# A change to a kernel

A Trainium2 kernel in Tile. Each change is traced through the code before it is run; then its result is given, and at the end why.

## The inputs

From the reference program:

~~~python
D_MODEL = 1024
BATCH = 1
SEQ = 1024
DEPTH = 2
GRID_W = 64
ROPE_THETA = 10000.0
EPS = 1e-6
NEG_INF = -1e30
Q_BLOCK = 128
MLA_HEADS = 4
MLA_Q_RANK = 192
MLA_KV_RANK = 128
MLA_NOPE_DIM = 64
MLA_ROPE_DIM = 32
MLA_V_DIM = 64
DIFF_HEADS = 4
DIFF_QK_DIM = 32
DIFF_V_DIM = 64
SWA_Q_HEADS = 4
SWA_KV_HEADS = 2
SWA_GROUP = SWA_Q_HEADS // SWA_KV_HEADS
SWA_HEAD_DIM = 64
WINDOW = 128
SWA_BLOCK = 128
NA_HEADS = 4
NA_HEAD_DIM = 64
NA_ROWS_MAX = 8
NA_COLS = 16
D_FF = 4 * D_MODEL
A_OUT = MLA_HEADS * MLA_V_DIM
B_OUT = DIFF_HEADS * DIFF_V_DIM
C_OUT = SWA_Q_HEADS * SWA_HEAD_DIM
D_OUT = NA_HEADS * NA_HEAD_DIM
MIX_WIDTH = A_OUT + B_OUT + C_OUT + D_OUT
IN_COLS = sum(IN_SPLIT_WIDTHS)
kernel_name = 'hybrid_parallel_head_group_encoder'
_drawn_inputs = setup_inputs
def setup_inputs(seed: int = 0) -> dict:
    key = jax.random.key(seed)
    ks = jax.random.split(key, 24)
    f32 = jnp.float32
    L = DEPTH
    def nrm(k, shape, scale):
        return jax.random.normal(k, shape, f32) * scale
    def gain(k, shape):
        return 1.0 + 0.05 * jax.random.normal(k, shape, f32)
    return {
        'x': nrm(ks[0], (BATCH, SEQ, D_MODEL), 1.0),
        'norm1_g': gain(ks[1], (L, D_MODEL)),
        'w_in': nrm(ks[2], (L, D_MODEL, IN_COLS), D_MODEL ** -0.5),
        'mla_q_norm_g': gain(ks[3], (L, MLA_Q_RANK)),
        'mla_w_uq': nrm(ks[4], (L, MLA_Q_RANK, MLA_HEADS * (MLA_NOPE_DIM + MLA_ROPE_DIM)), MLA_Q_RANK ** -0.5),
        'mla_kv_norm_g': gain(ks[5], (L, MLA_KV_RANK)),
        'mla_w_uk': nrm(ks[6], (L, MLA_KV_RANK, MLA_HEADS * MLA_NOPE_DIM), MLA_KV_RANK ** -0.5),
        'mla_w_uv': nrm(ks[7], (L, MLA_KV_RANK, MLA_HEADS * MLA_V_DIM), MLA_KV_RANK ** -0.5),
        'diff_lambda_q1': nrm(ks[8], (L, DIFF_QK_DIM), 0.1),
        'diff_lambda_k1': nrm(ks[9], (L, DIFF_QK_DIM), 0.1),
        'diff_lambda_q2': nrm(ks[10], (L, DIFF_QK_DIM), 0.1),
        'diff_lambda_k2': nrm(ks[11], (L, DIFF_QK_DIM), 0.1),
        'diff_subln_g': gain(ks[12], (L, DIFF_V_DIM)),
        'swa_sinks': nrm(ks[13], (L, SWA_Q_HEADS), 0.5),
        'na_rpb': nrm(ks[14], (L, NA_HEADS, 2 * NA_ROWS_MAX - 1, 2 * NA_COLS - 1), 0.1),
        'out_g_mla': gain(ks[15], (L, A_OUT)),
        'out_g_swa': gain(ks[16], (L, C_OUT)),
        'out_g_na': gain(ks[17], (L, D_OUT)),
        'w_out': nrm(ks[18], (L, MIX_WIDTH, D_MODEL), MIX_WIDTH ** -0.5),
        'norm2_g': gain(ks[19], (L, D_MODEL)),
        'w_up': nrm(ks[20], (L, D_MODEL, D_FF), D_MODEL ** -0.5),
        'w_down': nrm(ks[21], (L, D_FF, D_MODEL), D_FF ** -0.5),
        'final_norm_g': gain(ks[22], (D_MODEL,)),
    }
def setup_inputs(seed=0):
    import zlib
    import numpy as np
    out = dict(_drawn_inputs(seed))
    spreads = {}
    factors = {'mla_q_norm_g': 3.214,
     'diff_lambda_q1': 3.061,
     'diff_lambda_k1': 3.862,
     'diff_subln_g': 3.44,
     'swa_sinks': 8.0,
     'out_g_mla': 3.482,
     'out_g_swa': 3.324,
     'out_g_na': 3.584}
    for name, (base, spread) in spreads.items():
        noise = np.random.default_rng([zlib.crc32(name.encode()), seed]).standard_normal(out[name].shape)
        drawn = base * np.exp(spread * noise) if base else spread * noise
        out[name] = __import__('jax').numpy.asarray(drawn.astype(out[name].dtype))
    for name, factor in factors.items():
        out[name] = (out[name] * factor).astype(out[name].dtype)
    return out
~~~

## The kernel

This version passes the check below. Parts that the changes do not touch are left out, as marked.

~~~python
import math
from contextlib import ExitStack, contextmanager
from collections import deque
from itertools import chain
import numpy as np
import concourse.bass as bass
import concourse.tile as tile
from concourse import mybir
F = mybir.dt.float32
R = mybir.dt.float32r
I32 = mybir.dt.int32
AF = mybir.ActivationFunctionType
ALU = mybir.AluOpType
AX = mybir.AxisListType.X
P = 128
S = 1024
DM = 1024
EPS = 1e-6
NEG = -1e30
LAYERS = 2
T_CQ, T_CQR, T_CKV = 0, 1, 2
T_BQ, T_BK, T_BV = (3, 6), (4, 7), (5, 8)
T_DQ, T_DK, T_DV = (9, 12), (10, 13), (11, 14)
# ... lines 24 to 26 left out
    def rope(c0, g, f):
        return c0 + np.arange(P).reshape(g, 2, f).transpose(1, 0, 2).ravel()
# ... lines 29 to 36 left out
def host_constants():
    t = np.arange(S, dtype=np.float32)
    def tables(dim):
        half = dim // 2
        ex = (np.arange(0, dim, 2, dtype=np.float32) / np.float32(dim)).astype(np.float64)
        inv = (1.0 / (10000.0 ** ex).astype(np.float32).astype(np.float64)).astype(np.float32)
        ang = (t[None, :] * inv[:, None]).astype(np.float64)
        row = np.arange(P) % half
        c, s = np.cos(ang).astype(np.float32)[row], np.sin(ang).astype(np.float32)[row]
        s = np.where(np.arange(P)[:, None] < 64, s, -s)
        return np.ascontiguousarray(c), np.ascontiguousarray(s)
    c32, s32 = tables(32)
    c64, s64 = tables(64)
    q, k = np.arange(P)[:, None], np.arange(P)[None, :]
    swa = np.zeros((P, 3, P), np.float32)
    swa[:, 0][k < q] = NEG
    swa[:, 2][k > q] = NEG
    return {"c32": c32, "s32": s32, "c64": c64, "s64": s64, "swa": swa, "ident": np.eye(P, dtype=np.float32)}
def neighbours():
    a = np.arange(P)
    q, k = a[:, None], a[None, :]
    r, c, rk, ck = q // 8, q % 8, k // 8, k % 8
    start = np.clip(r - 4, 0, 8)
    row_ok = (rk >= start) & (rk <= start + 7)
    out = np.full((P, 6, P), -1)
    for slot, ok in enumerate((row_ok & (ck >= c), row_ok, row_ok & (ck < c), row_ok, row_ok, row_ok)):
        at = (rk - r + 7) * 31 + 8 * (slot % 3 - 1) + ck - c + 15
        out[:, slot] = np.where(np.broadcast_to(ok, (P, P)), at, -1)
    return out
def tiles_of(w, k):
    n, rows, cols = w.shape
    return w.reshape(n, rows // (k * P), k, P, cols // P, P).transpose(0, 4, 1, 3, 2, 5)
def layout(i):
    def padded(a, axis):
        z = np.zeros([1 if n == axis else s for n, s in enumerate(a.shape)], a.dtype)
        return np.concatenate([a, z], axis)
    n = LAYERS
# ... lines 74 to 83 left out
    q = np.concatenate([np.stack(cols, 1), np.zeros((n, 3, 64, P), uq.dtype)], 2).reshape(n, 6, P, P)
    kv = [i[w][:, None, :, t * P:(t + 1) * P] for w in ("mla_w_uk", "mla_w_uv") for t in range(2)]
    w = np.concatenate([q] + kv + [np.zeros((n, 2, P, P), uq.dtype)], 1)
    out["w_lat"] = w.reshape(n, 3, 4, P, P).transpose(0, 1, 3, 2, 4)
    rpb = padded(i["na_rpb"].reshape(n, 4, 465), 2)
    rpb[..., 465] = NEG
    out["bias"] = rpb[..., neighbours()]
    col = lambda a: a.reshape(n, -1, P).transpose(2, 0, 1).reshape(P, -1)
    gq = np.concatenate([i["mla_q_norm_g"], np.zeros((n, 64), np.float32)], 1)
    sub = np.concatenate([i["diff_subln_g"]] * 2, 1)
    lam = np.stack([i["diff_lambda_" + s] for s in ("q1", "q2", "k1", "k2")], 1)
    wide = lambda a: np.broadcast_to(a.reshape(1, -1), (P, a.size))
    out["par"] = np.concatenate(
        [col(i["norm1_g"]), col(i["norm2_g"]), i["final_norm_g"].reshape(8, P).T]
        + [col(i["out_g_" + s]) for s in ("mla", "swa", "na")]
        + [col(i["mla_kv_norm_g"]), col(gq), col(sub), wide(i["swa_sinks"])], 1)
    out["lam"] = wide(lam)
    return {k: np.ascontiguousarray(v) for k, v in out.items()}
class Trunk:
    def __init__(self, ctx, tc, d, out):
        self.ctx, self.tc, self.nc, self.d, self.out = ctx, tc, tc.nc, d, out
        self.ahead, self.tails = 4, deque()
        pool = lambda **k: ctx.enter_context(tc.tile_pool(**k))
        self.const = pool(name="const", bufs=1)
        self.xp = pool(name="xp", bufs=8)
        self.big = pool(name="big", bufs=16)
        self.wp = pool(name="wp", bufs=3)
        self.cp = pool(name="cols", bufs=2)
        self.dram = pool(name="dram", bufs=1, space=bass.MemoryType.DRAM)
    def load(self, out, in_):
        self.nc.sync.dma_start(out, in_)
    def store(self, out, in_):
        self.nc.sync.dma_start(out, in_)
    def keep(self, out, in_):
        self.nc.sync.dma_start(out, in_)
    @contextmanager
    def banks(self, **n):
        self.phase = getattr(self, "phase", 0) + 1
        with self.tc.tile_pool(name=f"ps{self.phase}", bufs=1, space=bass.MemoryType.PSUM,
                               reuse_waits="tile") as self.psum:
            self.nbanks = n
            yield
    def bank(self, tag, shape=(P, 512)):
        return self.psum.tile(list(shape), F, tag=tag, bufs=self.nbanks[tag], name=tag)
    def mm_ps(self):
        return self.bank("mm")
    def big_tile(self, dt, name):
        return self.big.tile([P, S], dt, tag="big", name=name)
    def tt(self, out, a, b, op=ALU.mult, eng=None):
        (eng or self.nc.vector).tensor_tensor(out=out, in0=a, in1=b, op=op)
    def split(self, hi, lo, src, scale=None, eng=None):
        nc = self.nc
        if scale is None:
            nc.scalar.activation(hi, src, AF.Copy)
            self.tt(lo, src, hi.bitcast(F), ALU.subtract, eng)
        else:
            nc.scalar.activation(hi, src, AF.Copy, scale=scale)
            nc.vector.scalar_tensor_tensor(
                out=lo, in0=src, scalar=scale, in1=hi.bitcast(F), op0=ALU.mult, op1=ALU.subtract)
    def weights(self, src, pool=None, bufs=3):
        pool = pool or self.wp
        st = self.wp.tile([P, 4, P], F, tag="ws", bufs=2, name="ws")
        self.load(st, src)
        wh = pool.tile([P, 4, P], R, tag="wh", bufs=bufs, name="wh")
        wl = pool.tile([P, 4, P], R, tag="wl", bufs=bufs, name="wl")
        self.split(wh, wl, st, eng=self.nc.gpsimd)
        return [(wh[:, k], wl[:, k]) for k in range(4)]
    def wtile(self, src, **kw):
        return self.weights(src[0], **kw) + self.weights(src[1], **kw)
    def passes(self, ps, w, x, sl, start, stop):
        mm = self.nc.tensor.matmul
        mm(ps, w[0], x[0][:, sl], start=start, stop=False)
        mm(ps, w[0], x[1][:, sl], start=False, stop=False)
        mm(ps, w[1], x[0][:, sl], start=False, stop=stop)
    def product(self, ps, ws, xs, n, start=True, stop=True):
        last = len(ws) - 1
        for k, (w, x) in enumerate(zip(ws, xs)):
            self.passes(ps, w, x, slice(n * 512, n * 512 + 512), start and k == 0, stop and k == last)
    def several(self, srcs, xs, banks, ahead=None):
        for c in range(2):
            ws = ahead if ahead and c == 0 else [self.weights(s[c]) for s in srcs]
            for k in range(4):
                for w, b in zip(ws, banks):
                    for n in range(2):
                        self.passes(b[n], w[k], xs[4 * c + k], slice(n * 512, n * 512 + 512),
                                    c == 0 and k == 0, c == 1 and k == 3)
    def rsqrt_cols(self, ms):
        nc = self.nc
        n = ms.shape[1]
        r = self.cp.tile([P, n], F, tag="rs_r", name="rs_r")
        t = self.cp.tile([P, n], F, tag="rs_t", name="rs_t")
        nc.vector.tensor_scalar(r.bitcast(I32), ms.bitcast(I32), -0.5, 1597463007.0, ALU.mult, ALU.add)
        for _ in range(3):
            nc.vector.scalar_tensor_tensor(out=t, in0=r, scalar=-0.5, in1=r, op0=ALU.mult, op1=ALU.mult)
            self.tt(t, t, ms)
            nc.vector.scalar_tensor_tensor(out=r, in0=t, scalar=1.5, in1=r, op0=ALU.add, op1=ALU.mult)
        return r
    def rstd_cols(self, sq, count, rhs):
        nc = self.nc
        g = rhs.shape[1]
        ps = self.bank("mm", [P, 8 * g])
        for t in range(8):
            nc.tensor.matmul(ps[:, t * g:(t + 1) * g], sq[:, t * P:(t + 1) * P], rhs, start=True, stop=True)
        ms = self.cp.tile([P, 8 * g], F, tag="ms", name="ms")
        nc.vector.tensor_scalar(ms, ps, 1.0 / count, EPS, ALU.mult, ALU.add)
        return self.rsqrt_cols(ms)
    def rows_of(self, col, grid=False):
        n = col.shape[1]
        ps = self.bank("mm", [n, P])
        self.nc.tensor.transpose(ps, col, self.ident)
        sb = self.cp.tile([n, P], F, tag="rows", name="rows")
        self.nc.vector.tensor_copy(sb, ps)
        dr = self.dram.tile([n, P], F, tag="rows", bufs=4, name="drows")
        if grid:
            flat = dr.rearrange("a b -> (a b)").rearrange("(r b c) -> b r c", r=16, b=8)
            self.store(flat, sb.rearrange("b (r c) -> b r c", r=16))
        else:
            self.store(dr, sb)
        return dr
    def spread(self, dst, rows, j=0, g=1):
        src = rows.rearrange("(t g) p -> g t p", g=g)[j]
        n = dst.shape[0]
        self.load(dst.rearrange("p (t q) -> p t q", t=8), src.partition_broadcast(n))
    def spread_here(self, dst, col):
        for half in range(2):
            ps = self.mm_ps()
            for t in range(4):
                c = half * 4 + t
                self.nc.tensor.matmul(ps[:, t * P:(t + 1) * P], col[:, c:c + 1].broadcast_to([P, P]), self.ident,
                                      start=True, stop=True)
            self.nc.vector.tensor_copy(dst[:, half * 512:half * 512 + 512], ps)
    def setup(self):
        nc, d = self.nc, self.d
        tile = lambda shape, name, dt=F: self.const.tile(shape, dt, name=name)
# ... lines 218 to 228 left out
        self.rb = tile([P, S], "rb")
# ... lines 230 to 232 left out
        def take(*shape):
            nonlocal at
            n = math.prod(shape)
            v = par[:, at:at + n]
            at += n
            return v.rearrange("p (l k) -> p l k", l=shape[0]) if len(shape) > 1 else v
        L = LAYERS
        self.g1, self.g2, self.gfin = take(L, 8), take(L, 8), take(8)
        self.gout = {n: take(L, 2) for n in ("mla", "swa", "na")}
        self.gkv, self.gq, gsub, self.sink = take(L), take(L, 2), take(L), take(L, 4)
        lam = self.big_tile(F, "lam").rearrange("p (l f) -> p l f", l=L)[:, :, 0:256]
        self.load(lam[:, :, 0:128], d["lam"].rearrange("p (l f) -> p l f", l=L))
        self.gsub = tile([P, L], "g_sub")
# ... lines 246 to 256 left out
    def squares(self, tiles, pool, tag, bufs):
        acc = None
        for x in tiles:
            s = pool.tile([P, S], F, tag=tag, bufs=bufs, name="sq")
            self.nc.scalar.activation(s, x, AF.Square)
            if acc is None:
                acc = s
            else:
                self.tt(acc, acc, s, ALU.add)
        return acc
    def normed(self, g, tile):
        xs = []
        for k in range(8):
            h, l = tile(f"xh{k}"), tile(f"xl{k}")
            self.split(h, l, self.x[k], scale=g[:, k:k + 1])
            xs.append((h, l))
        return xs
    def attention(self, l):
        nc, tc, d = self.nc, self.tc, self.d
        rb = self.rb
        sbuf = lambda name: tc.tile_pool(name=f"{name}{l}", bufs=1, reuse_waits="tile")
        w_in = lambda t: d["w_in"][l, t]
        dr = lambda shape, name: self.dram.tile(shape, F, tag=name, bufs=1, name=name)
        mix = [None] * 8
        qb, kb, vb = dr([2, 2, 2, 4, 16, S], "qb"), dr([2, 2, 2, 4, 16, S], "kb"), dr([4, P, 8, P], "vb")
        qd, kd, vd = dr([2, 2, P, S], "qd"), dr([2, 2, P, S], "kd"), dr([4, P, 8, P], "vd")
        qc, kc, vc = dr([2, 2, 2, 2, 32, S], "qc"), dr([2, 2, 2, 32, S], "kc"), dr([2, P, 8, P], "vc")
        lat, krd = dr([2, 3, P, S], "lat"), dr([2, 2, 16, S], "krd")
        qa = dr([2, 2, P, S], "qan"), dr([2, 2, 4, 16, S], "qar")
        ka, va = dr([2, 2, P, S], "kan"), dr([4, P, 8, P], "va")
        flat = lambda t: t.rearrange("a h g f s -> a (h g f) s")
        def evacs_b(t):
            return [self.ev_rope(tabs, flat(qb[:, t]), 32 ** -0.5), self.ev_rope(tabs, flat(kb[:, t]), None),
                    self.ev_plain(rb, None, self.to_values(vb[2 * t:2 * t + 2]))]
        def one(t, xs, ev):
            ws = self.wtile(w_in(t))
            for n in range(2):
                ps = self.mm_ps()
                self.product(ps, ws, xs, n)
                ev(n, ps)
        def proj_d():
            for t in range(2):
                one(T_DQ[t], xs, self.ev_grid(rb, self.to_parts(qd[:, t], 0.125)))
                yield True
                one(T_DK[t], xs, self.ev_grid(rb, self.to_parts(kd[:, t])))
                yield True
                one(T_DV[t], xs, self.ev_grid(rb, self.to_values(vd[2 * t:2 * t + 2])))
                yield True
        def proj_c():
            tabs = self.table("64", rb)
            for t in range(2):
                one(T_CQ2[t], xs, self.ev_rope(tabs, flat(qc[:, t]), 0.125))
                yield True
            one(T_CK, xs, self.ev_rope(tabs, flat(kc), None))
            yield True
            one(T_CV, xs, self.ev_plain(rb, None, self.to_values(vc)))
            yield True
        rows = []
        y = {"b": [], "d": [], "c": [], "a": []}
        with sbuf("att") as self.ap:
            with self.banks(mm=2, tr=2, sb=3, pv=1):
                with sbuf("proj") as self.pp:
                    first = [w_in(t) for t in (T_BQ[0], T_BK[0], T_BV[0])]
                    saved = d["x"]
                    if l == 0:
                        self.x = []
                        ahead = []
                        for k in range(8):
                            x = self.xp.tile([P, S], F, tag="x", name=f"x{k}")
                            self.load(x, d["x"][k])
                            self.x.append(x)
                            if k < 3:
                                ahead.append(self.weights(first[k][0]))
                    else:
                        saved = self.dram.tile([8, P, S], F, tag="saved", bufs=1, name="saved")
                        for k in range(8):
                            self.keep(saved[k], self.x[k])
                        ahead = None
                    xs = self.normed(self.g1[:, l], lambda n: self.big_tile(R, n))
                    def wave():
                        return [(self.bank(a), self.bank(b)) for a, b in (("sb", "sb"), ("sb", "tr"), ("tr", "pv"))]
                    banks = wave()
                    acc = self.squares(self.x, self.ap, "p", self.NP)
                    self.several(first, xs, banks, ahead)
                    self.spread_here(rb, self.rstd_cols(acc, DM, self.ones[:, 0:1]))
                    tabs = self.table("32", rb)
                    self.eng = nc.vector
                    for t in range(2):
                        for ev, b in zip(evacs_b(t), banks):
                            for n in range(2):
                                ev(n, b[n])
                        if t == 0:
                            banks = wave()
                            self.several([w_in(t) for t in (T_BQ[1], T_BK[1], T_BV[1])], xs, banks)
                        self.eng = nc.gpsimd
                    fill = chain(self.proj_latent(l, one, xs, rb, tabs, lat, krd, rows), proj_d())
                    self.weave(chain.from_iterable(self.attn_b(l, t, qb, kb, vb, y["b"]) for t in range(2)),
                               fill, self.RB, self.LB)
                    fill = chain(proj_c(), self.latent_up(l, lat, rows, qa, ka, va))
                    self.weave(self.attn_d(l, qd, kd, vd, y["d"]), fill, self.RD, self.LD)
                gout = lambda n: self.gout[n][:, l]
                self.tails.append(self.mix_b(mix, y["b"], self.gsub[:, l:l + 1]))
                self.tails.append(self.mix_group(mix, 4, y["d"], gout("na")))
                self.weave(self.attn_c(l, qc, kc, vc, y["c"]))
                self.tails.append(self.mix_group(mix, 2, y["c"], gout("swa")))
                self.weave(self.attn_a(l, qa, ka, krd, va, y["a"]))
                self.tails.append(self.mix_group(mix, 6, y["a"], gout("mla"), nc.vector))
            with self.banks(mm=8), sbuf("wo") as wo:
                held = deque()
                def rest():
                    ps, ws, n, x = held.popleft()
                    self.product(ps, ws, mix[6:], n, start=False)
                    sl = slice(n * 512, n * 512 + 512)
                    self.tt(x[:, sl], ps, x[:, sl], ALU.add)
                for m in range(8):
                    x = self.xp.tile([P, S], F, tag="x", name=f"x{m}")
                    self.load(x, saved[m])
                    self.x[m] = x
                    ws = self.wtile(d["w_out"][l, m], pool=wo, bufs=5)
                    for n in range(2):
                        self.tick()
                        if len(held) == 7:
                            self.drain()
                            rest()
                        ps = self.mm_ps()
                        self.product(ps, ws[:6], mix[:6], n, stop=False)
                        held.append((ps, ws[6:], n, x))
                while held:
                    rest()
    NP, RB, RD, LB, LD = 6, (2, 1), (3, 1), 100, 100
    def weave(self, main, fill=iter(()), ratio=(1, 0), lead=0):
        due = 0
        while True:
            with self.tc.high_priority(offset=lead):
                if next(main, None) is None:
                    break
            self.tick()
            due += ratio[1]
            while due >= ratio[0]:
                due -= ratio[0]
                next(fill, None)
        for _ in fill:
            pass
    def table(self, name, rb):
        out = []
        for n in "cs":
            t = self.pp.tile([P, S], F, tag="tab" + n, bufs=1, name="tab" + n)
            self.load(t, self.d[n + name])
            self.tt(t, t, rb)
            out.append(t)
        return out
    def part(self):
        return self.pp.tile([P, 512], F, tag="part", bufs=3, name="part")
    def both(self):
        return self.pp.tile([P, 2, 512], R, tag="both", bufs=2, name="both")
    def scaled(self, out, ps, scale, by):
        if scale is None:
            self.tt(out, ps, by)
        else:
            self.nc.vector.scalar_tensor_tensor(out=out, in0=ps, scalar=scale, in1=by, op0=ALU.mult, op1=ALU.mult)
    def emit_parts(self, src, dst, rows=slice(0, P), scale=None):
        b = self.both()
        self.split(b[rows, 0], b[rows, 1], src, scale, self.eng)
        for o, rr in dst:
            self.keep(o, b.bitcast(F)[rr])
    def ev_rope(self, tabs, dst, scale):
        def ev(n, ps):
            sl = slice(n * 512, n * 512 + 512)
            c, s = tabs
            t1, t2 = self.part(), self.part()
            self.scaled(t1, ps, scale, c[:, sl])
            self.scaled(t2[0:64], ps[64:128], scale, s[64:128, sl])
            self.scaled(t2[64:128], ps[0:64], scale, s[0:64, sl])
            self.tt(t1, t1, t2, ALU.add, self.eng)
            self.emit_parts(t1, [(dst[:, :, sl].rearrange("a p s -> p a s"), slice(0, P))])
        return ev
    def ev_plain(self, rb, scale, then):
        def ev(n, ps):
            y = self.part()
            self.scaled(y, ps, scale, rb[:, n * 512:n * 512 + 512])
            then(n, y)
        return ev
    def ev_grid(self, rb, then):
        ys = []
        def ev(n, ps):
            if n == 0:
                ys.extend([self.part(), self.part()])
            order = lambda t, i: t.rearrange("p (r b c) -> p b r c", b=8, c=8)[:, 4 * i:4 * i + 4]
            for i, y in enumerate(ys):
                self.tt(y.rearrange("p (b r c) -> p b r c", b=4, r=16)[:, :, n * 8:(n + 1) * 8],
                        order(ps, i), order(rb[:, n * 512:n * 512 + 512], i))
            if n == 1:
                for i, y in enumerate(ys):
                    then(i, y)
        return ev
    def to_parts(self, dst, scale=None):
        def then(n, y):
            sl = slice(n * 512, n * 512 + 512)
            self.emit_parts(y, [(dst[:, :, sl].rearrange("a p s -> p a s"), slice(0, P))], scale=scale)
        return then
    def to_values(self, dst):
        nc = self.nc
        def then(n, y):
            ps = self.mm_ps()
            for k in range(4):
                nc.tensor.transpose(ps[:, k * P:(k + 1) * P], y[:, k * P:(k + 1) * P], self.ident)
            src = ps.rearrange("p (k h d) -> p h k d", k=4, h=2)
            b = self.both()
            v = b.rearrange("p h (k e) -> p h k e", k=4)
            nc.scalar.activation(v[..., 0:64], src, AF.Copy)
            self.tt(v[..., 64:128], src, v.bitcast(F)[..., 0:64], ALU.subtract)
            self.keep(dst[:, :, n * 4:n * 4 + 4].rearrange("h p k e -> p h (k e)"), b.bitcast(F))
        return then
    def latent_parts(self, y, g, rows, n, dst, squares):
        nc = self.nc
        sl = slice(n * 512, n * 512 + 512)
        sq = self.part()
        nc.scalar.activation(sq[:rows], y[:rows], AF.Square)
        ps = self.bank("mm", [P, 4])
        for t in range(4):
            nc.tensor.matmul(ps[:, t:t + 1], sq[:rows, t * P:(t + 1) * P], self.ones[:rows, 0:1],
                             start=True, stop=True)
        nc.vector.tensor_copy(squares[:, n * 4:n * 4 + 4], ps)
        self.emit_parts(y[:rows], [(dst[:, :rows, sl].rearrange("a p s -> p a s"), slice(0, rows))],
                        slice(0, rows), g[:rows])
    def proj_latent(self, l, one, xs, rb, tabs, lat, krd, rows_out):
        nc = self.nc
        squares = [self.col("sq%d" % i, 8) for i in range(3)]
        for i, t, g in ((0, T_CQ, self.gq[:, l, 0:1]), (2, T_CKV, self.gkv[:, l:l + 1])):
            one(t, xs, self.ev_plain(rb, None, lambda n, y: self.latent_parts(y, g, P, n, lat[:, i], squares[i])))
            yield True
        c, s = tabs
        def ev(n, ps):
# ... lines 490 to 497 left out
            self.emit_parts(y[64:112], [
                (krd[:, 0, :, sl].rearrange("a p s -> p a s"), slice(64, 80)),
                (krd[:, 1, :, sl].rearrange("a p s -> p a s"), slice(96, 112))], slice(64, 112))
            self.latent_parts(y, self.gq[:, l, 1:2], 64, n, lat[:, 1], squares[1])
        one(T_CQR, xs, ev)
        q, k = squares[0], squares[2]
        self.tt(q, q, squares[1], ALU.add)
        for m, count in ((q, 192), (k, 128)):
            nc.vector.tensor_scalar(m, m, 1.0 / count, EPS, ALU.mult, ALU.add)
            rows_out.append(self.rows_of(self.rsqrt_cols(m)))
        yield True
    def latent_up(self, l, lat, rows, qa, ka, va):
        nc, d = self.nc, self.d
        rq, rkv = self.big_tile(F, "rq"), self.big_tile(F, "rkv")
        self.spread(rq, rows[0])
        self.spread(rkv, rows[1])
        parts = []
        for i, r in ((0, P), (1, 64), (2, P)):
            p = []
            for j in range(2):
                t = self.big_tile(R, "latp")
                self.load(t.bitcast(F)[:r], lat[j, i, :r])
                p.append(t[:r])
            parts.append(tuple(p))
        tabs = self.table("32", rq)
        scale = 96 ** -0.5
        (qn, qr), kn = qa, ka
        low = lambda w: (w[0][:64], w[1][:64])
        def two(ws, xs, ev):
            for n in range(2):
                ps = self.mm_ps()
                self.product(ps, ws, xs, n)
                ev(n, ps)
        w0 = self.weights(d["w_lat"][l, 0])
        two([w0[0], low(w0[1])], parts[0:2],
            self.ev_rope(tabs, qr.rearrange("a h g f s -> a (h g f) s"), scale))
        yield True
        plain = lambda r, s, dst: self.ev_plain(r, s, self.to_parts(dst))
        two([w0[2], low(w0[3])], parts[0:2], plain(rq, scale, qn[:, 0]))
        yield True
        w1 = self.weights(d["w_lat"][l, 1])
        two(w1[2:3], parts[2:3], plain(rkv, None, kn[:, 0]))
        yield True
        w2 = self.weights(d["w_lat"][l, 2])
        for t in range(2):
            two(w2[t:t + 1], parts[2:3], self.ev_plain(rkv, None, self.to_values(va[2 * t:2 * t + 2])))
            yield True
        two([w1[0], low(w1[1])], parts[0:2], plain(rq, scale, qn[:, 1]))
        yield True
        two(w1[3:4], parts[2:3], plain(rkv, None, kn[:, 1]))
        yield True
    def stack(self, dt=R):
        return self.xp.tile([P, S], dt, tag="x", name="stack")
    def col(self, tag, n=1):
        return self.cp.tile([P, n], F, tag=tag, bufs=4, name=tag)
    def pv_out(self, pv, y, j, half, grid=False):
        t = self.ap.tile([P, 512], R, tag="ptl", bufs=3, name="pvt").bitcast(F)[0:64]
        self.nc.scalar.activation(t, pv[64:128], AF.Copy)
        a, b, o = pv[0:64], t, y[j * 64:(j + 1) * 64]
        if grid:
            a, b = (v.rearrange("p (b r c) -> p b r c", b=4, r=16) for v in (a, b))
            o = o.rearrange("p (r b c) -> p b r c", b=8, c=8)[:, 4 * half:4 * half + 4]
        else:
            o = o[:, half * 512:half * 512 + 512]
        self.tt(o, a, b, ALU.add)
    def denominators(self, z, dst, grid=False):
        r = self.col("rz", 8)
        self.nc.vector.reciprocal(r, z)
        rows = self.rows_of(r, grid)
        yield
        self.spread(dst, rows)
        yield
    def times(self, y, rz, eng=None):
        self.tt(y, y, rz, eng=eng or self.nc.gpsimd)
        yield
    def tick(self):
        while self.tails:
            if next(self.tails[0], self) is not self:
                return
            self.tails.popleft()
    def drain(self):
        while self.tails:
            self.tick()
    def rz_tile(self):
        return self.ap.tile([P, S], F, tag="rz", bufs=2, name="rz")
    def ypair(self):
        return self.ap.tile([P, S], F, tag="y", bufs=2, name="y")
    def ptile(self):
        return self.ap.tile([P, S], F, tag="p", bufs=self.NP, name="p")
    def vtile(self, src):
        v = self.ap.tile([P, 8, P], R, tag="v", bufs=2, name="v")
        self.load(v.bitcast(F), src)
        return v
    def transposed(self, w):
        return [self.ap.tile([P, 512], R, tag=n, bufs=3, name=n)[:, :w] for n in ("pth", "ptl")]
    def softmax(self, passes, qt, z):
        nm, p = self.col("nm", 2), self.ptile()
        for n in range(2):
            ps = self.bank("sb")
            sl = slice(n * 512, n * 512 + 512)
            for i, (q, k) in enumerate(passes):
                self.nc.tensor.matmul(ps, q[:, qt * P:(qt + 1) * P], k[:, sl],
                                      start=i == 0, stop=i == len(passes) - 1)
            self.nc.vector.tensor_tensor_reduce(
                out=p[:, sl], in0=ps, in1=self.zero.bitcast(F), scale=-1.0,
                scalar=nm[:, 0:1] if n else 3e38, op0=ALU.add, op1=ALU.min, accum_out=nm[:, n:n + 1])
        self.nc.scalar.activation(p, p, AF.Exp, bias=nm[:, 1:2], scale=-1.0, accum_out=z)
        return p
    def dense(self, heads):
        nc = self.nc
        ready = []
        def product(job, j, h, lo):
            probs, g, v, y, half, done = job
            if g % 2 == 0 and j == 0:
                self.pv = self.bank("pv")
            out = self.pv[:, (g % 2) * 256:(g % 2) * 256 + 256]
            for k in range(2):
                kt = j * 2 + k
                sl = slice(k * 256, k * 256 + 256)
                nc.tensor.matmul(out, v[:, kt], h[:, sl], start=kt == 0, stop=False)
                nc.tensor.matmul(out, v[:, kt], lo[:, sl], start=False, stop=kt == 7)
            if j == 3:
                if g % 2:
                    self.pv_out(self.pv, y, half, g // 2)
                if g == 3:
                    done()
        def step(job, j):
            t = self.bank("tr")
            for k in range(2):
                for i, p in enumerate(job[0]):
                    nc.tensor.transpose(t[:, k * 256 + i * P:k * 256 + (i + 1) * P],
                                        p[:, (j * 2 + k) * P:(j * 2 + k + 1) * P], self.ident)
            h, lo = self.transposed(512)
            self.split(h, lo, t)
            ready.append((job, j, h, lo))
            if len(ready) > 1:
                product(*ready.pop(0))
        job = None
        for head in heads:
            tile_probs, *rest = head()
            for g in range(4):
                probs = []
                for i in range(2):
                    probs.append(tile_probs(g * 2 + i))
                    if job:
                        step(job, 2 * i)
                        step(job, 2 * i + 1)
                job = (probs, g, *rest)
                yield True
        for j in range(4):
            step(job, j)
        product(*ready.pop(0))
        yield True
    def attn_b(self, l, t, qb, kb, vb, out):
        nc = self.nc
        pair = {}
        def head(h2):
            if h2 == 0:
                pair["y"], pair["rz"] = self.ypair(), self.rz_tile()
            y, rz = pair["y"], pair["rz"]
            qk = []
            for c in range(2):
                g = h2 * 2 + c
                q, k = self.stack(), self.stack()
                qf, kf = q.bitcast(F), k.bitcast(F)
                for i, (a, b) in enumerate(((0, 0), (0, 1), (1, 0))):
                    self.load(qf[i * 32:(i + 1) * 32], qb[a, t, :, g])
                    self.load(kf[i * 32:(i + 1) * 32], kb[b, t, :, g])
                qk.append([(q[0:96], k[0:96])])
            v = self.vtile(vb[2 * t + h2])
            z = [self.col("z0", 8), self.col("z1", 8)]
            def probs(qt):
                ps = []
                for c in range(2):
                    ps.append(self.softmax(qk[c], qt, z[c][:, qt:qt + 1]))
                c = self.col("cb")
                nc.vector.reciprocal(c, z[1][:, qt:qt + 1])
                nc.vector.tensor_scalar(c, c, z[0][:, qt:qt + 1], self.nlam[:, l:l + 1], ALU.mult, ALU.mult)
                nc.scalar.activation(ps[1], ps[1], AF.Copy, scale=c)
                self.tt(ps[0], ps[0], ps[1], ALU.add, nc.gpsimd)
                return ps[0]
            def done():
                self.tails.append(self.denominators(z[0], rz[h2 * 64:(h2 + 1) * 64]))
            return probs, v, y, h2, done
        yield from self.dense([lambda h2=h2: head(h2) for h2 in range(2)])
        self.tails.append(self.sub_norm(pair["y"], pair["rz"], out))
    def sub_norm(self, y, rz, out):
        nc = self.nc
        self.tt(y, y, rz, eng=nc.gpsimd)
        yield
        sq = self.rz_tile()
        nc.scalar.activation(sq, y, AF.Square)
        r = self.rstd_cols(sq, 64, self.pairs)
        yield
        r = self.rows_of(r)
        yield
        rb = self.rz_tile()
        for h2 in range(2):
            self.spread(rb[h2 * 64:(h2 + 1) * 64], r, h2, 2)
        yield
        self.tt(y, y, rb, eng=nc.gpsimd)
        kept = self.dram.tile([P, S], F, tag="yb", bufs=2, name="yb")
        self.keep(kept, y)
        out.append(kept)
        yield
    def attn_a(self, l, qa, kn, krd, va, ys):
        qn, qr = qa
        out = []
        def head(h):
            t, h2 = divmod(h, 2)
            if h2 == 0:
                out.append((self.ypair(), self.rz_tile()))
            y, rz = out[t]
            tl = []
            for nope, rope in (((qn[0, t], qr[0, :, h])), (kn[0, t], krd[0]),
                               (qn[1, t], qr[1, :, h]), (kn[1, t], krd[1])):
                s = self.stack()
                self.load(s.bitcast(F)[0:64], nope[h2 * 64:(h2 + 1) * 64])
                self.load(s.bitcast(F)[64:96], rope)
                tl.append(s[0:96])
            qh, kh, ql, kl = tl
            passes = [(qh, kh), (qh, kl), (ql, kh)]
            v = self.vtile(va[h])
            z = self.col("za", 8)
            def probs(qt):
                return self.softmax(passes, qt, z[:, qt:qt + 1])
            def done():
                self.tails.append(self.denominators(z, rz[h2 * 64:(h2 + 1) * 64]))
                if h2:
                    self.tails.append(self.times(y, rz, self.nc.vector))
            return probs, v, y, h2, done
        yield from self.dense([lambda h=h: head(h) for h in range(4)])
        ys += [y for y, _ in out]
    def banded(self, qs, qhi, kk, kl, v, y, j, finish, grid=False):
        nc = self.nc
        mm = nc.tensor.matmul
        tiles, pair = {}, {}
        def score(i):
            if i % 2 == 0:
                pair["p"] = self.ptile()
            at = i % 2 * 512
            lo, hi = max(i - 1, 0), min(i + 1, 7)
            ks = slice(lo * P, (hi + 1) * P)
            s0, w = at + (lo - i + 1) * P, (hi - lo + 1) * P
            ps = self.bank("sb")[:, :w]
            mm(ps, qs[:, i * P:(i + 1) * P], kk[:, ks], start=True, stop=False)
            mm(ps, qhi[:, i * P:(i + 1) * P], kl[:, ks], start=False, stop=True)
            tiles[i] = pair["p"][:, at:at + 384]
            finish(ps, pair["p"][:, s0:s0 + w], i)
        def parts(kb):
            t = self.bank("tr")
            i0, i1 = max(kb - 1, 0), min(kb + 1, 7)
            for i in range(i0, i1 + 1):
                nc.tensor.transpose(t[:, (i - i0) * P:(i - i0 + 1) * P],
                                    tiles[i][:, (kb - i + 1) * P:(kb - i + 2) * P], self.ident)
            w = (i1 - i0 + 1) * P
            h, l = self.transposed(w)
            self.split(h, l, t[:, :w])
            return h, l, i0, i1
        def apply(pv, half, kb, part):
            h, l, i0, i1 = part
            q0, q1 = max(i0, half * 4), min(i1, half * 4 + 3) + 1
            src = slice((q0 - i0) * P, (q1 - i0) * P)
            dst = pv[:, (q0 - half * 4) * P:(q1 - half * 4) * P]
            mm(dst, v[:, kb], h[:, src], start=False, stop=False)
            mm(dst, v[:, kb], l[:, src], start=False, stop=kb == 4 + 3 * half)
        for i in range(self.ahead):
            score(i)
        yield True
        pv = self.zeroed()
        held = []
        for kb in range(8):
            if kb + self.ahead < 8:
                score(kb + self.ahead)
            part = parts(kb)
            if kb in (3, 4):
                held.append(part)
            if kb <= 4:
                apply(pv, 0, kb, part)
            else:
                apply(pv, 1, kb, part)
            if kb == 4:
                self.pv_out(pv, y, j, 0, grid)
                pv = self.zeroed()
                for i, p in enumerate(held):
                    apply(pv, 1, 3 + i, p)
            yield True
        self.pv_out(pv, y, j, 1, grid)
    def zeroed(self):
        pv = self.bank("pv")
        self.nc.tensor.matmul(pv, self.zero[:, 0:P], self.zero, start=True, stop=False)
        return pv
    def attn_d(self, l, qd, kd, vd, ys):
        nc = self.nc
        for t in range(2):
            y, rz = self.ypair(), self.rz_tile()
            kl = self.stack()
            self.load(kl.bitcast(F), kd[1, t])
            for h2 in range(2):
                h = 2 * t + h2
                bias = self.ap.tile([P, 6, P], F, tag="bias", bufs=1, name="bias")
                self.load(bias, self.d["bias"][l, h])
                kk, qs = self.stack(), self.stack()
                rows = slice(h2 * 64, (h2 + 1) * 64)
                for i in range(2):
                    self.load(kk.bitcast(F)[i * 64:(i + 1) * 64], kd[0, t, rows])
                    self.load(qs.bitcast(F)[i * 64:(i + 1) * 64], qd[i ^ h2, t, rows])
                v = self.vtile(vd[h])
                z = self.col("z0", 8)
                def finish(ps, p, i):
                    b0 = {0: 4, 7: 3}.get(i, 0)
                    w = ps.shape[1]
                    nm = self.col("nb")
                    nc.vector.tensor_tensor_reduce(
                        out=p, in0=ps, in1=bias[:, b0:b0 + w // P].rearrange("p a b -> p (a b)"),
                        scale=-1.0, scalar=3e38, op0=ALU.add, op1=ALU.min, accum_out=nm)
                    nc.scalar.activation(p, p, AF.Exp, bias=nm, scale=-1.0, accum_out=z[:, i:i + 1])
                yield from self.banded(qs, qs[rows], kk, kl[rows], v, y, h2, finish, True)
                self.tails.append(self.denominators(z, rz[h2 * 64:(h2 + 1) * 64], True))
            self.tails.append(self.times(y, rz))
            ys.append(y)
    def attn_c(self, l, qc, kc, vc, ys):
        nc = self.nc
        mask = self.ap.tile([P, 6, P], F, tag="bias", bufs=1, name="mask")[:, 0:3]
        self.load(mask, self.d["swa"])
        for kv in range(2):
            kk, kl = self.stack(), self.stack()
            for i in range(2):
                self.load(kk.bitcast(F)[i * 64:(i + 1) * 64], kc[0, :, kv])
            self.load(kl.bitcast(F)[0:64], kc[1, :, kv])
            v = self.vtile(vc[kv])
            y, rz = self.big_tile(F, "yc"), self.rz_tile()
            for g in range(2):
                h = kv * 2 + g
                qs = self.stack()
                for i in range(2):
                    self.load(qs.bitcast(F)[i * 64:(i + 1) * 64], qc[i, kv, :, g])
                z, es = self.col("z0", 8), self.col("z1", 8)
                sink = self.sink[:, l, h:h + 1]
                def finish(ps, p, i):
                    w = ps.shape[1]
                    s0 = 1 if i == 0 else 0
                    m, nm = self.col("mx"), self.col("nb")
                    nc.vector.tensor_tensor_reduce(
                        out=p, in0=ps, in1=mask[:, s0:s0 + w // P].rearrange("p a b -> p (a b)"),
                        scale=1.0, scalar=-3e38, op0=ALU.add, op1=ALU.max, accum_out=m)
                    nc.vector.tensor_scalar(nm, m, sink, -1.0, ALU.max, ALU.mult)
                    nc.scalar.activation(p, p, AF.Exp, bias=nm, accum_out=z[:, i:i + 1])
                    nc.scalar.activation(es[:, i:i + 1], sink, AF.Exp, bias=nm)
                yield from self.banded(qs, qs[0:64], kk, kl[0:64], v, y, g, finish)
                self.tt(z, z, es, ALU.add)
                self.tails.append(self.denominators(z, rz[g * 64:(g + 1) * 64]))
            self.tails.append(self.times(y, rz))
            ys.append(y)
    def mixed(self, y, g):
        h, l = self.big_tile(R, "mixh"), self.big_tile(R, "mixl")
        self.split(h, l, y, scale=g)
        return h, l
    def mix_b(self, mix, ys, g):
        for t, y in enumerate(ys):
            yt = self.rz_tile()
            self.load(yt, y)
            yield
            mix[t] = self.mixed(yt, g)
            yield
    def mix_group(self, mix, k0, ys, g, eng=None):
        acc = self.squares(ys, self.ap, "rz", 2)
        yield
        r = self.rstd_cols(acc, 256, self.ones[:, 0:1])
        yield
        r = self.rows_of(r)
        yield
        rb = self.rz_tile()
        self.spread(rb, r)
        yield
        for t, y in enumerate(ys):
            self.tt(y, y, rb, eng=eng or self.nc.gpsimd)
            yield
        for t, y in enumerate(ys):
            mix[k0 + t] = self.mixed(y, g[:, t:t + 1])
            yield
    def mlp(self, l):
        nc, tc, d = self.nc, self.tc, self.d
        rb = self.rb
        with self.banks(mm=8), tc.tile_pool(name=f"mlp{l}", bufs=1, reuse_waits="tile") as mp:
            def evac(h, lo, n, ps):
                sl = slice(n * 512, n * 512 + 512)
                r = mp.tile([P, 512], F, tag="r", bufs=2, name="r")
                nc.vector.scalar_tensor_tensor(out=r, in0=ps, scalar=0.0, in1=rb[:, sl],
                                               op0=ALU.max, op1=ALU.mult)
                a = mp.tile([P, 512], F, tag="a", bufs=2, name="a")
                nc.scalar.activation(a, r, AF.Square)
                nc.scalar.activation(h[:, sl], r, AF.Square)
                self.tt(lo[:, sl], a, h.bitcast(F)[:, sl], ALU.subtract)
            act = lambda: (self.big_tile(R, "ah"), self.big_tile(R, "al"))
            xs = self.normed(self.g2[:, l], lambda n: mp.tile([P, S], R, tag=n, name=n))
            first = [(self.mm_ps(), self.mm_ps()) for _ in range(3)]
            self.several([d["w_up"][l, f] for f in range(3)], xs, first)
            acc = self.squares(self.x, mp, "sq", 3)
            self.spread_here(rb, self.rstd_cols(acc, DM, self.ones[:, 0:1]))
            for g in range(8):
                acts = []
                for f in range(4):
# ... lines 901 to 904 left out
                    for n in range(2):
                        if ws is None:
                            ps = first[f][n]
                        else:
                            ps = self.mm_ps()
                            self.product(ps, ws, xs, n)
# ... lines 911 to 919 left out
    def finish(self):
        nc = self.nc
        with self.banks(mm=8), self.tc.tile_pool(name="fin", bufs=1, reuse_waits="tile") as fp:
            acc = self.squares(self.x, fp, "sq", 3)
            self.spread_here(self.rb, self.rstd_cols(acc, DM, self.ones[:, 0:1]))
            for k in range(8):
                eng = nc.vector
                eng.scalar_tensor_tensor(out=self.x[k], in0=self.x[k], scalar=self.gfin[:, k:k + 1], in1=self.rb,
                                         op0=ALU.mult, op1=ALU.mult)
                self.store(self.out[k], self.x[k])
    def run(self):
        self.setup()
        for l in range(LAYERS):
            self.attention(l)
            self.mlp(l)
        self.finish()
NAMES = [
    "x", "norm1_g", "w_in", "mla_q_norm_g", "mla_w_uq", "mla_kv_norm_g", "mla_w_uk", "mla_w_uv",
# ... lines 938 to 941 left out
def kernel(**inputs):
    import concourse.bacc as bacc
    from concourse.bass_utils import run_bass_kernel_spmd
    nc = bacc.Bacc("TRN2", target_bir_lowering=False, num_devices=1)
    given = layout({n: np.asarray(inputs[n]) for n in NAMES})
    arrays, d = {}, {}
    for n, a in given.items():
        arrays["in_" + n] = a
        d[n] = nc.dram_tensor("in_" + n, a.shape, F, kind="ExternalInput").ap()
    out = nc.dram_tensor("out", (8, P, S), F, kind="ExternalOutput").ap()
# ... lines 952 to 957 left out
~~~

## The check

Each version is built for the chip and then run in the instruction-level simulator with its race detector on. The run must end, and the outputs must be finite and agree with the reference within bounds. A version can fail by a data race, a semaphore race, a deadlock, NaN or inf, wrong values, a read of memory that it has not written, or a refusal by the build. The simulator fills memory that was never written with NaN and refuses most reads of bytes that still belong to an earlier tile. Tile gives a tile its slot at its first write; tiles of one tag take their slots in the order in which the code first writes them, while other ready work may be reordered; a deadlock over slots is found when the kernel is built.

## Change 1, to the kernel above

~~~diff
--- before.py
+++ after.py
@@ -102,7 +102,7 @@
 class Trunk:
     def __init__(self, ctx, tc, d, out):
         self.ctx, self.tc, self.nc, self.d, self.out = ctx, tc, tc.nc, d, out
-        self.ahead, self.tails = 4, deque()
+        self.ahead, self.tails, self.late = 4, deque(), None
         pool = lambda **k: ctx.enter_context(tc.tile_pool(**k))
         self.const = pool(name="const", bufs=1)
         self.xp = pool(name="xp", bufs=8)
@@ -354,13 +354,18 @@
                                fill, self.RB, self.LB)
                     fill = chain(proj_c(), self.latent_up(l, lat, rows, qa, ka, va))
                     self.weave(self.attn_d(l, qd, kd, vd, y["d"]), fill, self.RD, self.LD)
-                gout = lambda n: self.gout[n][:, l]
-                self.tails.append(self.mix_b(mix, y["b"], self.gsub[:, l:l + 1]))
-                self.tails.append(self.mix_group(mix, 4, y["d"], gout("na")))
-                self.weave(self.attn_c(l, qc, kc, vc, y["c"]))
-                self.tails.append(self.mix_group(mix, 2, y["c"], gout("swa")))
-                self.weave(self.attn_a(l, qa, ka, krd, va, y["a"]))
-                self.tails.append(self.mix_group(mix, 6, y["a"], gout("mla"), nc.vector))
+                with sbuf("late") as self.late:
+                    gout = lambda n: self.gout[n][:, l]
+                    self.tails.append(self.mix_b(mix, y["b"], self.gsub[:, l:l + 1]))
+                    self.tails.append(self.mix_group(mix, 4, y["d"], gout("na")))
+                    def group_c():
+                        yield from self.attn_c(l, qc, kc, vc, y["c"])
+                        self.tails.append(self.mix_group(mix, 2, y["c"], gout("swa")))
+                    self.weave(self.attn_a(l, qa, ka, krd, va, y["a"]), group_c(), self.RA, self.LA)
+                    while None in mix[:6]:
+                        self.tick()
+                    self.tails.append(self.mix_group(mix, 6, y["a"], gout("mla"), nc.vector))
+                self.late = None
             with self.banks(mm=8), sbuf("wo") as wo:
                 held = deque()
                 def rest():
@@ -383,6 +388,7 @@
                         held.append((ps, ws[6:], n, x))
                 while held:
                     rest()
+    RA, LA, RT = (1, 2), 0, 0
     NP, RB, RD, LB, LD = 6, (2, 1), (3, 1), 100, 100
     def weave(self, main, fill=iter(()), ratio=(1, 0), lead=0):
         due = 0
@@ -395,6 +401,8 @@
             while due >= ratio[0]:
                 due -= ratio[0]
                 next(fill, None)
+                if self.RT:
+                    self.tick()
         for _ in fill:
             pass
     def table(self, name, rb):
@@ -551,7 +559,10 @@
     def col(self, tag, n=1):
         return self.cp.tile([P, n], F, tag=tag, bufs=4, name=tag)
     def pv_out(self, pv, y, j, half, grid=False):
-        t = self.ap.tile([P, 512], R, tag="ptl", bufs=3, name="pvt").bitcast(F)[0:64]
+        if self.late:
+            t = self.late.tile([64, 512], F, tag="pvt", bufs=1, name="pvt")
+        else:
+            t = self.ap.tile([P, 512], R, tag="ptl", bufs=3, name="pvt").bitcast(F)[0:64]
         self.nc.scalar.activation(t, pv[64:128], AF.Copy)
         a, b, o = pv[0:64], t, y[j * 64:(j + 1) * 64]
         if grid:
@@ -728,7 +739,7 @@
             return probs, v, y, h2, done
         yield from self.dense([lambda h=h: head(h) for h in range(4)])
         ys += [y for y, _ in out]
-    def banded(self, qs, qhi, kk, kl, v, y, j, finish, grid=False):
+    def banded(self, qs, qhi, kk, kl, v, y, j, finish, grid=False, pvtag="pv"):
         nc = self.nc
         mm = nc.tensor.matmul
         tiles, pair = {}, {}
@@ -751,7 +762,10 @@
                 nc.tensor.transpose(t[:, (i - i0) * P:(i - i0 + 1) * P],
                                     tiles[i][:, (kb - i + 1) * P:(kb - i + 2) * P], self.ident)
             w = (i1 - i0 + 1) * P
-            h, l = self.transposed(w)
+            if self.late:
+                h, l = (self.late.tile([P, 384], R, tag=n, bufs=3, name=n)[:, :w] for n in ("bth", "btl"))
+            else:
+                h, l = self.transposed(w)
             self.split(h, l, t[:, :w])
             return h, l, i0, i1
         def apply(pv, half, kb, part):
@@ -764,7 +778,7 @@
         for i in range(self.ahead):
             score(i)
         yield True
-        pv = self.zeroed()
+        pv = self.zeroed(pvtag)
         held = []
         for kb in range(8):
             if kb + self.ahead < 8:
@@ -778,13 +792,13 @@
                 apply(pv, 1, kb, part)
             if kb == 4:
                 self.pv_out(pv, y, j, 0, grid)
-                pv = self.zeroed()
+                pv = self.zeroed(pvtag)
                 for i, p in enumerate(held):
                     apply(pv, 1, 3 + i, p)
             yield True
         self.pv_out(pv, y, j, 1, grid)
-    def zeroed(self):
-        pv = self.bank("pv")
+    def zeroed(self, tag):
+        pv = self.bank(tag)
         self.nc.tensor.matmul(pv, self.zero[:, 0:P], self.zero, start=True, stop=False)
         return pv
     def attn_d(self, l, qd, kd, vd, ys):
@@ -825,8 +839,9 @@
             for i in range(2):
                 self.load(kk.bitcast(F)[i * 64:(i + 1) * 64], kc[0, :, kv])
             self.load(kl.bitcast(F)[0:64], kc[1, :, kv])
-            v = self.vtile(vc[kv])
-            y, rz = self.big_tile(F, "yc"), self.rz_tile()
+            v = self.big_tile(R, "vc").rearrange("p (k e) -> p k e", k=8)
+            self.load(v.bitcast(F), vc[kv])
+            y, rz = self.big_tile(F, "yc"), self.big_tile(F, "rzc")
             for g in range(2):
                 h = kv * 2 + g
                 qs = self.stack()
@@ -844,7 +859,7 @@
                     nc.vector.tensor_scalar(nm, m, sink, -1.0, ALU.max, ALU.mult)
                     nc.scalar.activation(p, p, AF.Exp, bias=nm, accum_out=z[:, i:i + 1])
                     nc.scalar.activation(es[:, i:i + 1], sink, AF.Exp, bias=nm)
-                yield from self.banded(qs, qs[0:64], kk, kl[0:64], v, y, g, finish)
+                yield from self.banded(qs, qs[0:64], kk, kl[0:64], v, y, g, finish, pvtag="mm")
                 self.tt(z, z, es, ALU.add)
                 self.tails.append(self.denominators(z, rz[g * 64:(g + 1) * 64]))
             self.tails.append(self.times(y, rz))
@@ -855,19 +870,19 @@
         return h, l
     def mix_b(self, mix, ys, g):
         for t, y in enumerate(ys):
-            yt = self.rz_tile()
+            yt = self.big_tile(F, "yb")
             self.load(yt, y)
             yield
             mix[t] = self.mixed(yt, g)
             yield
     def mix_group(self, mix, k0, ys, g, eng=None):
-        acc = self.squares(ys, self.ap, "rz", 2)
+        acc = self.squares(ys, self.big, "big", 16)
         yield
         r = self.rstd_cols(acc, 256, self.ones[:, 0:1])
         yield
         r = self.rows_of(r)
         yield
-        rb = self.rz_tile()
+        rb = self.big_tile(F, "rbm")
         self.spread(rb, r)
         yield
         for t, y in enumerate(ys):
~~~

### Trace

1. Diff, in order.
- `__init__`: adds `self.late = None`.
- `attention`: opens pool `late`. `attn_a` becomes the main generator and `group_c()` the fill, at `RA`, `LA`. A loop ticks until `mix[:6]` is full.
- Constants: `RA, LA, RT = (1, 2), 0, 0`. `weave` gets an extra tick if `RT`, which is off.
- `pv_out`: SBUF tag `pvt`, bufs=1, [64, 512], in `late`.
- `banded`: tags `bth`/`btl`, 3 bufs of 384 columns. `zeroed(tag)`: group c accumulates in PSUM tag `mm`.
- `attn_c`: `v` and `rz` move to tag `big`.
- `mix_b`, `mix_group`: temporaries move from `rz` to `big`.

2. Space of `late`. `pvt` is 2048 B, and `bth` plus `btl` are 2*3*1536 = 9216 B, so 11264 B per partition. It opens after `proj` closes, and `proj` held tables 8192, `part` 6144 and `both` 8192 = 22528 B. It closes before `wo` opens. The growth fits in the space `proj` leaves.

3. Operands. `t` is [64, 512] F, written by ScalarE from `pv[64:128]` and read with `pv[0:64]`: one PSUM input, one SBUF input, the same partitions as before. `bth`/`btl` are R tiles written by `split`. `v.bitcast(F)` is loaded from `vc[kv]` before `v[:, kb]` is read. Each `mm` tile that `zeroed` takes is [P, 512] F, one bank, and `zeroed` starts all 512 columns before the `start=False` products. These are legal.

4. Does tag `x` (8 slots) overflow? `attn_a` holds 4 stacks per head, and group c holds `kk`, `kl`, `qs`. A new head's four follow the last read of the old four. Seven are live at most, so this closes.

5. Tag `p`, 6 slots. After fill 2, group c keeps 3 tiles, since `parts(2)` still reads tile 1. The second `tile_probs` of a main step makes `attn_a` hold 4, so 7 in code order. Is that a cycle? The old job's tiles are freed by transposes of `step(job, 2)` and `step(job, 3)`, which need no new `p` tile and may go ahead of the blocked write. By itself this closes.

6. Tag `big`, 16 slots. Six mixes take 12. The last group adds two squares and then `rb`, all dead before `mixed` makes the final 4, giving 16. Earlier, with `mix[0]`, `mix[1]`, `mix[4]`, `mix[5]` at 8, group c adds at most two `yc`, two `rzc` and one `vc`, 13 with little else. No overflow is visible.

7. Tag `y`, 2 slots. `attn_d` makes one `ypair()` per t, so two, and `ys.append(y)` hands both to `mix_group(mix, 4, y["d"], ...)`. Their last reads are `mix[k0 + t] = self.mixed(...)`. Previously `attn_c` ran with its own ticks before `attn_a` needed a `y`. Who now frees a slot before `attn_a` first writes its `y`?

8. Ticks. When the `attn_d` weave breaks, the last `denominators` and `times` have just been appended with no tick, and draining the fill does not tick. At least these wait, with `mix_b` and `mix_group` behind them. One segment per tick:
- ticks 1-2: `denominators`; tick 3: `times`;
- ticks 4-7: `mix_b`;
- tick 8: `squares`; tick 9: `rstd_cols` (tag `mm`); tick 10: `rows_of` (`mm`); tick 11: `spread`;
- ticks 12-13: `tt` on each y; ticks 14-15: `mixed`, the last reads of the two y tiles.
Any older leftover tail would only move these later.

9. First `y` write by `attn_a`. Main step m is followed by tick m and fills 2m-1, 2m. Main step 1 makes g0; step 2 processes job g0; step 3 processes job g1. `product` lags by one entry through `ready`, so g1 with j=3 is popped by the first `step` of main step 4. It calls `pv_out(self.pv, y, half, 0)`: ScalarE writes `pvt`, then `self.tt(o, a, b, ALU.add)` first writes the new `y`. Both slots still belong to group d, freed only by ticks 14 and 15. That add waits, and `pvt` (bufs=1) and bank `pv` stay held.

10. Is that only a delay, since later ready work may be issued first? The tail must be followed through tag `mm` (2 banks). Fill 1 is the four scores; fill n is kb = n-2.
- Fill 2 (m=1): `zeroed("mm")`, tile A.
- Fill 6 (m=3), kb=4: `pv_out(A)`, before main step 4 in code, so its `pvt` use completes; `zeroed` makes B.
- Fill 9 (m=5): kb=7, the last product into B.
- Fill 10 (m=5): `pv_out(B)` writes `pvt`. Its turn is after `attn_a`'s `pvt` tile from main step 4, which is held. B cannot be released.
- Fill 11 (m=6): next `banded`, `zeroed` makes C in the other bank. `pv_out(C)` also needs `pvt`, behind B's.
- Fill 15 (m=8), kb=4: `zeroed` makes D. B and C hold both banks.
- Tick 9 (m=9): `rstd_cols` takes an `mm` tile, after D in code order.

11. Closing the chain. `attn_a`'s add into `y` needs `mixed` of group d, which needs the product with `rb`, which needs `rows_of` and `rstd_cols` of ticks 9-10. Their `mm` tile follows D; D needs B or C freed; each needs `pvt`; `pvt` needs `attn_a`'s add. That is a cycle. Reordering does not open it, because each link is a data dependence, a held slot or the first-write order of one tag.

12. A second blockage points the same way. With `pv` held, product (g2, j=0) waits, three `pth` slots fill, and g2 j3 and g3 j0 hold both `tr` banks unsplit. `parts(7)` at fill 9 comes behind g3's remaining `tr` tiles, so B is not even completed.

13. Other hunks. `self.late = None` is set before layer 1, so `attn_d` there uses `ap`. The last `mix_group` uses `big` and `cp`, so it survives `late` closing. The tick loop before it only emits code. These close.

14. Weighing. Space, legality, `x` and `big` close, and `p` is tight but orderable. The cycle over `y`, `pvt` and `mm` follows from counted steps and does not depend on timing, and it appears when slots are allotted in layer 0. The forecast is a deadlock found by the build.

Verdict before the run: it deadlocks (chance of passing: 4 in 100).

### Result

The version deadlocked.

~~~text
DeadlockException: Deadlock detected!
Tile ws_6902 (needed by I-6903, InstDMACopy from kernel.py::114) is waiting for a slot of tag 'ws' (without tag= or offset=, a tile's tag is its name) of pool 'wp' (bufs=2); all of that tag's slots are held by ws_6822, ws_6828.
Tile v_5552 (needed by I-5553, InstDMACopy from kernel.py::114) is waiting for a slot of tag 'v' (without tag= or offset=, a tile's tag is its name) of pool 'att0' (bufs=2); all of that tag's slots are held by v_4576, v_5036.
Tile pv_4958 (needed by I-4959, InstMatmult from kernel.py::628) is waiting for a slot of tag 'pv' (without tag= or offset=, a tile's tag is its name) of pool 'ps1' (bufs=1); all of that tag's slots are held by pv_4719.
Tile stack_5543 (needed by I-5544, InstDMACopy from kernel.py::114) is waiting for a slot of tag 'x' of pool 'xp' (bufs=8); all of that tag's slots are held by stack_4615, stack_4616, stack_5024, stack_5027, stack_5030, stack_5033, stack_5134, stack_5540.
Tile y_4562 (needed by I-4948, InstTensorTensor from kernel.py::133) is waiting for a slot of tag 'y' (without tag= or offset=, a tile's tag is its name) of pool 'att0' (bufs=2); all of that tag's slots are held by y_3301, y_4087.
Tile pth_4994 (needed by I-4996, InstActivation from kernel.py::137) is waiting for a slot of tag 'pth' (without tag= or offset=, a tile's tag is its name) of pool 'att0' (bufs=3); all of that tag's slots are held by pth_4938, pth_4954, pth_4981.
Tile mm_5522 (needed by I-5523, InstMatmult from kernel.py::802) is waiting for a slot of tag 'mm' (without tag= or offset=, a tile's tag is its name) of pool 'ps1' (bufs=2); all of that tag's slots are held by mm_4914, mm_5261.
Tile sb_5184 (needed by I-5185, InstMatmult from kernel.py::610) is waiting for a slot of tag 'sb' (without tag= or offset=, a tile's tag is its name) of pool 'ps1' (bufs=3); all of that tag's slots are held by sb_5159, sb_5168, sb_5179.
[cut]
~~~

## Trying a fix

Steps 7 to 11 found this. y_4562, written by I-4948, is step 9's add; y_3301 and y_4087 are group d's pair. mm_4914 and mm_5261 fill `mm`, and pv_4719 keeps `pv`. The message is cut. The repair must emit group d's tails before `attn_a`.

~~~diff
--- before.py
+++ after.py
@@ -359,4 +359,5 @@
                     self.tails.append(self.mix_b(mix, y["b"], self.gsub[:, l:l + 1]))
                     self.tails.append(self.mix_group(mix, 4, y["d"], gout("na")))
+                    self.drain()
                     def group_c():
                         yield from self.attn_c(l, qc, kc, vc, y["c"])
~~~

The last reads of group d's y tiles, and the `mm` tiles they need, now precede the weave in code, so neither depends on `pvt` or group c. Then `mm` needs one accumulator and one tail bank, and `big` peaks at 14 in the weave and 16 at the end. Tag `p` still reaches 7 of 6 in code order; later transposes of the old job need no new `p` slot, so it should pass. An ordering fault hidden so far remains the risk. Chance of passing: 83 in 100.

The patched version passed the check.

The run confirms that emitting group d's tails before the weave removes the deadlock in the check; the patched version was not run on a chip. That tag `p` "still reaches 7 of 6" was counted, not tested alone.

"`big` peaks at 14 in the weave" is false: in code order, eight mixes, two `yc`, one `rzc` and one `vc` make 12.

The patch cures the fault. It gives up the placing of those tails between steps of `attn_a`. Ticking until `mix[4]` and `mix[5]` are set would emit the same tails, since group d's `mix_group` is the last in the queue. "The repair must emit group d's tails before `attn_a`" is stricter than needed: by the counts of steps 8 to 11, it would be enough that they precede the first `y` write in main step 4.

## Why change 1 failed

Tiles of one tag get slots in order of first write, as stated with the check, and a slot can pass on only after its tile's last reader. A reader emitted behind work that waits for its slot can therefore close a cycle.

Before the change, `attn_c` was woven first. Its 36 ticks covered the 15 that group d's outputs need before `attn_a` wrote a `y`.

On a chip. The build stops while the instructions are being ordered, so no program exists and nothing reaches a chip.

The trace in hindsight. The forecast was right. Steps 8 to 11 decided it: `y` at main step 4, its readers at ticks 14 and 15, `rstd_cols` behind D in `mm`. Recounted, these hold.

Step 4 is false where it says "Seven are live at most". The message shows eight `x` slots held and a ninth stack waiting, likely for `attn_a`'s third head, written ahead while other work was blocked. Seven is only the code-order count.

Step 12 matches the full `pth` and `pv` tags, and likely names the stop met first. Step 10's `pvt` link stands in no printed message line, and the list is cut. Steps 5 and 6 are consistent with the passing run, and the patched version keeps `pvt` with bufs=1.

To carry over. When two generators that once ran in turn are interleaved, count for each shared tag the tick at which the old holder's last reader is emitted against the new owner's first write. If the reader comes later, check that its own chain needs no slot queued behind work that itself waits, directly or through other tags, for the new owner's write.
